# A change to a kernel

A Trainium2 kernel in Tile for eight cores. Each change is traced through the code before it is run; then its result is given, and at the end why.

## The inputs

From the reference program:

~~~python
D_MODEL = 1024
BATCH = 1
SEQ = 1024
DEPTH = 1
N_META = 16
GLA_HEADS = 4
GLA_DK = D_MODEL // 2
GLA_DV = D_MODEL
GLA_DKH = GLA_DK // GLA_HEADS
GLA_DVH = GLA_DV // GLA_HEADS
GLA_RANK = 16
GATE_TAU = 16.0
CHUNK = 64
META_PAD = CHUNK - N_META
CONF_CH = D_MODEL
CONF_K = 31
D_FF = 2816
FFN_K = 3
IN_WIDTHS = (GLA_DK, GLA_DK, GLA_DV, GLA_DV, GLA_RANK, 2 * CONF_CH, D_MODEL, D_MODEL)
N_IN = sum(IN_WIDTHS)
RMS_EPS = 1e-6
LN_EPS = 1e-5
kernel_name = "gla_conformer_gated_hybrid_block"
_drawn_inputs = setup_float32
def setup_float32(seed: int = 0) -> dict:
    key = jax.random.key(0)
    ks = jax.random.split(key, 24)
    nrm = lambda k, shape, s: jax.random.normal(k, shape, jnp.float32) * s
    return {
        "x": nrm(ks[0], (BATCH, SEQ, D_MODEL), 1.0),
        "meta_tokens": nrm(ks[1], (N_META, D_MODEL), 1.0),
        "norm_mix_g": 1.0 + nrm(ks[2], (DEPTH, D_MODEL), 0.02),
        "w_in": nrm(ks[3], (DEPTH, D_MODEL, N_IN), D_MODEL ** -0.5),
        "w_alpha_up": nrm(ks[4], (DEPTH, GLA_RANK, GLA_DK), GLA_RANK ** -0.5),
        "b_alpha": nrm(ks[5], (DEPTH, GLA_DK), 0.1),
        "gla_norm_g": 1.0 + nrm(ks[6], (DEPTH, GLA_DV), 0.02),
        "w_gla_o": nrm(ks[7], (DEPTH, GLA_DV, D_MODEL), GLA_DV ** -0.5),
        "conf_dw_w": nrm(ks[8], (DEPTH, CONF_K, CONF_CH), CONF_K ** -0.5),
        "conf_dw_b": nrm(ks[9], (DEPTH, CONF_CH), 0.02),
        "conf_ln_g": 1.0 + nrm(ks[10], (DEPTH, CONF_CH), 0.02),
        "conf_ln_b": nrm(ks[11], (DEPTH, CONF_CH), 0.02),
        "w_conf_o": nrm(ks[12], (DEPTH, CONF_CH, D_MODEL), CONF_CH ** -0.5),
        "w_out": nrm(ks[13], (DEPTH, D_MODEL, D_MODEL), D_MODEL ** -0.5),
        "norm_ffn_g": 1.0 + nrm(ks[14], (DEPTH, D_MODEL), 0.02),
        "w_up": nrm(ks[15], (DEPTH, D_MODEL, 2 * D_FF), D_MODEL ** -0.5),
        "ffn_dw_w": nrm(ks[16], (DEPTH, FFN_K, D_FF), FFN_K ** -0.5),
        "ffn_dw_b": nrm(ks[17], (DEPTH, D_FF), 0.02),
        "w_down": nrm(ks[18], (DEPTH, D_FF, D_MODEL), D_FF ** -0.5),
        "final_norm_g": 1.0 + nrm(ks[19], (D_MODEL,), 0.02),
    }
def setup_float32(seed=0):
    import zlib
    import numpy as np
    out = dict(_drawn_inputs(seed))
    spreads = {}
    factors = {'norm_mix_g': 3.497,
     'b_alpha': 3.729,
     'gla_norm_g': 8.0,
     'conf_dw_b': 19.407,
     'conf_ln_g': 59.064,
     'conf_ln_b': 64.0,
     'norm_ffn_g': 12.124,
     'ffn_dw_b': 16.78,
     'final_norm_g': 8.046}
    for name, (base, spread) in spreads.items():
        noise = np.random.default_rng([zlib.crc32(name.encode()), seed]).standard_normal(out[name].shape)
        drawn = base * np.exp(spread * noise) if base else spread * noise
        out[name] = __import__('jax').numpy.asarray(drawn.astype(out[name].dtype))
    for name, factor in factors.items():
        out[name] = (out[name] * factor).astype(out[name].dtype)
    return out
def setup_inputs():
    return {k: jnp.asarray(v).astype(jnp.bfloat16) for k, v in setup_float32(0).items()}
~~~

## The kernel

This version passes the check below. Parts that the changes do not touch are left out, as marked.

~~~python
import contextlib
import concourse.bass as bass
from concourse import mybir
BF = mybir.dt.bfloat16
F32 = mybir.dt.float32
AF = mybir.ActivationFunctionType
OP = mybir.AluOpType
PSUM = bass.MemoryType.PSUM
def input_shard_spec():
    return {
        "w_alpha_up": (None, None, ("core_a", "core_b")),
        "b_alpha": (None, ("core_a", "core_b")),
# ... lines 13 to 15 left out
def kernel(tc, ins, outs):
# ... lines 17 to 21 left out
    KT = 8
    L = 1040
    NT = 130
    HT = 65
    pid = nc.sync.partition_id()
    hd = nc.sync.snap(pid >> 1)
    def after(a, b, sync=False, why="order"):
        kind = mybir.DependencyClass.Sync if sync else mybir.DependencyClass.NoSync
        tc.add_manual_dep(a.ins, b.ins.name, mybir.DependencyInfo(kind, mybir.DependencyReason.DATA), reason=why)
    with contextlib.ExitStack() as es:
        const = es.enter_context(tc.tile_pool(name="const", bufs=1))
        work = es.enter_context(tc.tile_pool(name="work", bufs=2))
        wpool = es.enter_context(tc.tile_pool(name="wp", bufs=7))
        pmm = es.enter_context(tc.tile_pool(name="pmm", bufs=4, space=PSUM))
        ptp = es.enter_context(tc.tile_pool(name="ptp", bufs=2, space=PSUM))
        pacc = es.enter_context(tc.tile_pool(name="pacc", bufs=2, space=PSUM))
        dram = es.enter_context(tc.tile_pool(name="dram", bufs=1, space=bass.MemoryType.DRAM))
        def ps_mm(shape, name="mm"):
            return pmm.tile(shape, F32, tag="mm", name=name)
# ... lines 41 to 43 left out
        wtp = const.tile([128, 8, KT, 128], BF, name="wtp", tag="wtp")
# ... lines 45 to 51 left out
        ldx(0)
        ldx(1)
        ldx(2)
        wa = const.tile([128, KT, 32], BF, name="wa")
        nc.vector.memset(wa[:], 0.0)
        nc.sync.dma_start(out=wa[:, :, 0:16], in_=w_in[:, 3072:3088].rearrange("(k p) c -> p k c", p=128))
        wk = tp_w(0, hd * 128 + 512)
        ldx(3)
        wq = tp_w(1, hd * 128)
        ldx(4)
        ldx(5)
        wv = tp_w(2, pid * 128 + 1024)
        ldx(6)
        ldx(7)
        wc2 = tp_w(3, pid * 128 + 3088 + 1024)
        wc1 = tp_w(4, pid * 128 + 3088)
        wgc = tp_w(5, pid * 128 + 6160)
        wr = tp_w(6, pid * 128 + 2048)
        wgg = tp_w(7, pid * 128 + 5136)
        ident = const.tile([128, 128], BF, name="ident")
        nc.gpsimd.memset(ident[:], 1.0)
        nc.gpsimd.affine_select(out=ident[:], in_=ident[:], compare_op=OP.is_equal, fill=0.0, base=0,
                                pattern=[[-1, 128]], channel_multiplier=1)
        mhalf = const.tile([128, 8], F32, name="mhalf")
        nc.gpsimd.memset(mhalf[:], -0.5)
        eps6 = const.tile([128, 1], F32, name="eps6")
        nc.gpsimd.memset(eps6[:], 1e-6)
        one1 = const.tile([128, 1], F32, name="one1")
        nc.gpsimd.memset(one1[:], 1.0)
        wup = const.tile([128, 128], BF, name="wup")
        nc.vector.memset(wup[:], 0.0)
        for g in range(4):
            nc.gpsimd.dma_start(out=wup[32 * g:32 * g + 16, :], in_=ins["w_alpha_up"][0])
        vec2 = const.tile([2, 128], BF, name="vec2")
        nc.gpsimd.dma_start(out=vec2[0:1, :], in_=ins["b_alpha"][:, :])
        nc.gpsimd.dma_start(out=vec2[1:2, :], in_=ins["conf_dw_b"][:, :])
        tri = const.tile([128, 128], BF, name="tri")
        nc.gpsimd.memset(tri[:], 1.0)
        nc.gpsimd.affine_select(out=tri[:], in_=tri[:], compare_op=OP.is_ge, fill=0.0, base=0,
                                pattern=[[1, 128]], channel_multiplier=-1)
        nc.gpsimd.memset(tri[0:64, 64:128], 0.0)
        resm = const.tile([128, L], BF, name="resm")
        nc.vector.memset(resm[:], 1.0)
        nc.vector.memset(resm[:, 0:1], 0.0)
        nc.vector.memset(resm[:, 16::64], 0.0)
        ones = const.tile([128, 128], BF, name="ones")
        nc.vector.memset(ones[:], 1.0)
        cwj = const.tile([36, 4, 128], BF, name="cwj")
        nc.vector.memset(cwj[:], 0.0)
        for s in range(4):
            nc.gpsimd.dma_start(out=cwj[5 - s:36 - s, s, :], in_=ins["conf_dw_w"][0])
        vecs = const.tile([128, 128], BF, name="vecs")
        nc.vector.memset(vecs[:], 0.0)
        r0 = 0
        for nm, rows in (("gla_norm_g", 8), ("conf_ln_g", 8), ("conf_ln_b", 8),
                         ("norm_ffn_g", 8), ("ffn_dw_w", 66), ("ffn_dw_b", 22)):
            src = ins[nm]
            if nm == "ffn_dw_w":
                src = src[0].rearrange("k (m p) -> (k m) p", p=128)
            else:
                src = src[0].rearrange("(m p) -> m p", p=128)
            nc.gpsimd.dma_start(out=vecs[r0:r0 + rows, :], in_=src)
            r0 += rows
        hal = dram.tile([16, 1024], BF, name="hal")
        nc.gpsimd.dma_start(out=hal[0:2, :], in_=ins["meta_tokens"][14:16, :])
        nc.gpsimd.dma_start(out=hal[2:16, :].rearrange("(j t) d -> j t d", t=2),
                            in_=x[0:896, :].rearrange("(j q) d -> j q d", q=128)[:, 126:128, :])
        pre6 = nc.scalar.preload_act_table_set("natural_log_exp_and_others")
        wz = const.tile([128, 512], BF, name="wz", tag="aS")
        nc.vector.memset(wz[:], 0.0)
        wzp = ps_mm([128, 512], name="wzp")
        for i in range(9):
            nc.tensor.matmul(wzp[:], lhsT=wz[:, 0:128], rhs=wz[:], start=True, stop=True)
        pv0 = ptp.tile([128, 8], BF, tag="tp", name="pv0")
        nc.tensor.transpose(pv0[:], vec0[:], ident[0:8, 0:8])
        gmix = const.tile([128, 8], F32, name="gmix")
        nc.vector.tensor_copy(gmix[:], pv0[:])
        pv2 = ptp.tile([128, 2], BF, tag="tp", name="pv2")
        nc.tensor.transpose(pv2[:], vec2[:], ident[0:2, 0:2])
        v2T = const.tile([128, 2], F32, name="v2T")
# ... lines 132 to 175 stand in the diff
        qS = const.tile([128, L], BF, name="qS")
        aS = const.tile([128, L], BF, name="aS", tag="aS")
        gS = const.tile([128, L], F32, name="gS")
        bS = const.tile([128, L], F32, name="bS")
        Eq = const.tile([128, L], BF, name="Eq")
        Ek = const.tile([128, L], BF, name="Ek")
        bm = const.tile([128, 17], F32, name="bm")
        bl = const.tile([128, 17], F32, name="bl")
        T16 = 1.0 / 16.0
        def proj(w, c0, n):
            p = ps_mm([128, 512])
            for k in range(KT):
# ... lines 188 to 200 stand in the diff
            ab = work.tile([128, 400], F32, name="ab")
            nc.scalar.activation(ab[:, 0:n], pz[:, 0:n], AF.Abs, bias=balpha)
            after(nc.scalar.activation(ab[:, 0:n], ab[:, 0:n], AF.Exp, scale=-1.0), pre6)
            nc.scalar.activation(ab[:, 0:n], ab[:, 0:n], AF.Ln, bias=one1[:])
            nc.vector.tensor_sub(gS[:, c0:c0 + n], gS[:, c0:c0 + n], ab[:, 0:n])
            nc.vector.tensor_tensor_scan(out=bS[:, c0:c0 + n], data0=resm[:, c0:c0 + n], data1=gS[:, c0:c0 + n], initial=0.0,
                                         op0=OP.mult, op1=OP.add)
            ca, cb = CH[pi]
            e0 = c0
            if pi == 0:
                nc.gpsimd.tensor_copy(bm[:, 0:1], bS[:, 7:8])
                nc.gpsimd.tensor_copy(bl[:, 0:1], bS[:, 15:16])
                ca, e0 = 1, 16
            nch = cb - ca
            nc.gpsimd.tensor_copy(bm[:, ca:cb], bS[:, e0 + 31:e0 + 64 * nch:64])
# ... lines 216 to 234 stand in the diff
        exps.append(nc.scalar.activation(fs[:, 0:16], fs[:, 0:16], AF.Exp, scale=T16))
        pre18 = nc.scalar.preload_act_table_set("silu_and_others")
        for e in exps:
            after(pre18, e)
        def act18(*a, **kw):
# ... lines 240 to 260 stand in the diff
                c0, n = cols(i)
                nc.tensor.transpose(p[0:n, i - a, :], kS[:, c0:c0 + n], ident[:])
            nc.scalar.copy(kT[0:nn, a:b, :], p[0:nn, 0:b - a, :])
            p = ps_mm([128, 4, 128])
            for i in range(a, b):
                c0, n = cols(i)
# ... lines 267 to 278 stand in the diff
                for j in range(4):
                    i = 1 + 4 * grp + j
                    if 2 * i - 1 + half < 16:
                        nc.tensor.matmul(p[:, j, :], lhsT=kT[64 * half:64 * half + 64, i, :],
                                         rhs=v_sb[64 * half:64 * half + 64, i, :], start=True, stop=True)
# ... lines 284 to 311 stand in the diff
        nc.vector.tensor_copy(vT[:], pv[:])
        ggla = vT[:, 0:8]
        lng = vT[:, 8:16]
        lnb = vT[:, 16:24]
        gffn = vT[:, 24:32]
        fw = vT[:, 32:98].rearrange("p (k m) -> p k m", k=3)
        fb = vT[:, 98:120]
        snd = [const.tile([128, 8, w * NT], BF, name=f"snd{i}") for i, w in enumerate((1, 2, 2))]
        rcv = [const.tile([128, 8, w * NT], BF, name=f"rcv{i}") for i, w in enumerate((1, 2, 2))]
        def a2a(rcv, snd, name):
            with tc.collective(replica_groups=groups, shared_outs=[rcv[:]], sems=1, stream=name) as cc:
# ... lines 323 to 330 stand in the diff
                if pi == 0:
# ... lines 332 to 338 stand in the diff
            for i, rho in enumerate(rhos):
                for d in range(9):
                    for g in range(4):
                        nc.tensor.matmul(p[32 * g:32 * g + 32, 256 * i:256 * i + 260 - lo], lhsT=Wd[:, g, 4 * d + 3 - rho, :],
                                         rhs=Y[:, g, lo + d:260 + d], start=(d == 0), stop=(d == 8))
            for i, rho in enumerate(rhos):
                o = 256 * i
                if lo == 3:
                    nc.scalar.activation(snd[0][:, 0, rho - 2:rho - 1], p[:, 0:1], AF.Identity, bias=cbias)
                    o = 1
                nc.scalar.activation(snd[0][:, :, 2 + rho:NT:4], p[:, o:o + 256].rearrange("p (s t) -> p s t", t=32),
                                     AF.Identity, bias=cbias)
        nc.vector.tensor_copy(snd[0][:, 1:8, 0:2], snd[0][:, 0:7, 128:130])
        a2a(rcv[0], snd[0], "x0")
        gate_proj(wr, snd[1], NT, AF.Silu, 1.0)
        for (a, b) in ((0, 1), (1, 5), (5, 9)):
            p = ps_mm([128, 4, 128])
            for i in range(a, b):
                c0, n = cols(i)
                nc.tensor.matmul(p[:, i - a, 0:n], lhsT=v_sb[0:n, i, :], rhs=scT[0:n, i, 0:n], start=(i == a), stop=(i == 0),
                                 skip_group_check=True)
                if i > 0:
                    for half in (0, 1):
                        c = 1 + 2 * (i - 1) + half
                        nc.tensor.matmul(p[:, i - a, 64 * half:64 * half + 64], lhsT=Sp[:, c, :],
                                         rhs=qS[:, c0 + 64 * half:c0 + 64 * half + 64], start=False, stop=(i == b - 1 and half == 1),
                                         skip_group_check=True)
            if a == 0:
                nc.vector.tensor_copy(snd[1][:, 0, 0:2], p[:, 0, 14:16])
            else:
# ... lines 369 to 376 stand in the diff
                for j in range(2):
                    for n_, k in enumerate(ks):
                        nc.tensor.matmul(p[:, j, h:h + 1], lhsT=sq[:, k, HT * j:HT * j + HT], rhs=ones[:, 0:1],
                                         start=(n_ == 0), stop=(n_ == len(ks) - 1))
            st = work.tile([HT, 2, G], F32, name="st")
# ... lines 382 to 399 stand in the diff
            nc.tensor.matmul(p[:], lhsT=ones[:], rhs=crv[:, k, :], start=(k == 0), stop=(k == KT - 1))
        mu = work.tile([128, NT], F32, name="mu")
        nc.vector.tensor_scalar(out=mu[:], in0=p[:], scalar1=1.0 / 1024, scalar2=None, op0=OP.mult)
        cc_ = const.tile([128, KT, NT], BF, name="cc_", tag="Ek")
        nc.vector.tensor_tensor(out=cc_[:], in0=crv, in1=mu[:].unsqueeze(1).to_broadcast([128, KT, NT]), op=OP.subtract)
# ... lines 405 to 418 stand in the diff
            i = nc.sync.dma_start(out=dst.rearrange("p (k c) -> p k c", k=kt), in_=src.rearrange("(k p) c -> p k c", p=128))
            if len(wdma) >= 2:
                after(i, wdma[-2], sync=True, why="pace")
            wdma.append(i)
        def mat1024(src, name, tile=None):
            parts = []
            for h in range(2):
                t = tile[:, 4096 * h:4096 * h + 4096] if tile is not None else wpool.tile([128, 4096], BF, tag="w", name=f"{name}{h}")[:]
                wload(t, src[:, 512 * h:512 * h + 512], 8, 512)
                parts.append(t.rearrange("p (k c) -> p k c", k=8))
            return lambda m, k: parts[m // 4][:, k, 128 * (m % 4):128 * (m % 4) + 128]
        xo = const.tile([128, 1024], BF, name="xo")
        xh = const.tile([2, 1024], BF, name="xh", tag="mx")
        nc.sync.dma_start(out=xo[:], in_=x[bass.ds(pid * 128, 128), :])
        nc.sync.dma_start(out=xh[:], in_=hal[bass.ds(pid * 2, 2), :])
        gfin = const.tile([128, 1024], BF, name="gfin")
        nc.sync.dma_start(out=gfin[:], in_=ins["final_norm_g"].rearrange("(o d) -> o d", o=1).to_broadcast([128, 1024]))
        wco = mat1024(ins["w_conf_o"][0], "wco")
        wo_t = const.tile([128, 8192], BF, name="wo_t", tag="big")
        wo = mat1024(ins["w_gla_o"][0], "wo", wo_t)
        wout = mat1024(ins["w_out"][0], "wout")
        wu = ins["w_up"][0]
        wups = []
        pair = None
        for j in range(11):
            if 3 <= j < 7:
                if j % 2 == 1:
                    pair = const.tile([128, 8192], BF, name=f"wu{j}", tag=("uT" if j == 5 else "wtp"))
                t = pair[:, 4096 * ((j - 1) % 2):4096 * ((j - 1) % 2) + 4096]
            else:
                t = wpool.tile([128, 4096], BF, tag="w", name=f"wu{j}")[:]
            wload(t[:, 0:2048], wu[:, 256 * j:256 * j + 256], 8, 256)
            wload(t[:, 2048:4096], wu[:, 2816 + 256 * j:2816 + 256 * j + 256], 8, 256)
            wups.append(t.rearrange("p (h k c) -> p h k c", h=2, k=8))
        wd = ins["w_down"][0]
        wds = []
        for j in range(6):
            kts = 4 if j < 5 else 2
            t = wpool.tile([128, 4096], BF, tag="w", name=f"wd{j}")[:]
            wload(t[:, 0:1024 * kts], wd[512 * j:512 * j + 128 * kts, :], kts, 1024)
            wds.append(t.rearrange("p (k c) -> p k c", k=4))
        hT = const.tile([128, KT, NT], BF, name="hT")
        pt = ptp.tile([128, 8, 128], BF, tag="tp", name="pt")
        pt2 = ptp.tile([128, 8, 2], BF, tag="tp", name="pt2")
        for k in range(KT):
            nc.tensor.transpose(pt[:, k, :], xo[:, 128 * k:128 * k + 128], ident[:])
            nc.tensor.transpose(pt2[:, k, :], xh[:, 128 * k:128 * k + 128], ident[0:2, 0:2])
        nc.vector.tensor_copy(hT[:, :, 2:NT], pt[:])
        nc.vector.tensor_copy(hT[:, :, 0:2], pt2[:])
        MG = ((0, 3), (3, 6), (6, 8))
        def big(w, rhs, evac):
            for (a, b) in MG:
                p = ps_mm([128, 3, NT])
                for m in range(a, b):
# ... lines 473 to 495 stand in the diff
            nc.vector.tensor_add(mg[:, a:b, :], mg[:, a:b, :], t[:, 0:b - a, :])
        big(wo, z, ev_gla)
        h1 = const.tile([128, KT, NT], BF, name="h1", tag="qS")
        sq3 = work.tile([128, KT, NT], BF, name="sq")
        def ev_out(a, b, p):
            nc.vector.scalar_tensor_tensor(out=h1[:, a:b, :], in0=p, scalar=0.5, in1=hT[:, a:b, :], op0=OP.mult, op1=OP.add)
# ... lines 502 to 508 stand in the diff
                                           op0=OP.mult, op1=OP.mult)
        act = const.tile([128, 22, 128], BF, name="act", tag="Wd")
        for j in range(11):
            w = wups[j]
            for mm in range(2):
                m = 2 * j + mm
                p = ps_mm([128, 2, NT])
                for h in range(2):
                    for k in range(KT):
                        nc.tensor.matmul(p[:, h, :], lhsT=w[:, h, k, 128 * mm:128 * mm + 128], rhs=u2[:, k, :],
                                         start=(k == 0), stop=(k == KT - 1))
                t = work.tile([128, 128], F32, name="fft", bufs=3)
                nc.scalar.activation(t[:], p[:, 0, 2:130], AF.Identity, scale=fw[:, 2, m:m + 1], bias=fb[:, m:m + 1])
                nc.vector.scalar_tensor_tensor(out=t[:], in0=p[:, 0, 1:129], scalar=fw[:, 1, m:m + 1], in1=t[:], op0=OP.mult, op1=OP.add)
                nc.vector.scalar_tensor_tensor(out=t[:], in0=p[:, 0, 0:128], scalar=fw[:, 0, m:m + 1], in1=t[:], op0=OP.mult, op1=OP.add)
                sl = work.tile([128, 128], BF, name="ffs", bufs=3)
                act18(sl[:], t[:], AF.Silu)
                nc.vector.tensor_mul(act[:, m, :], sl[:], p[:, 1, 2:130])
        po = [pacc.tile([128, 512], F32, tag="acc", name=f"po{h}") for h in range(2)]
        for j in range(6):
            kts = 4 if j < 5 else 2
            w = wds[j]
            for kk in range(kts):
                m = 4 * j + kk
                for h in range(2):
                    nc.tensor.matmul(po[h][:], lhsT=act[:, m, :], rhs=w[:, kk, 512 * h:512 * h + 512], start=(m == 0), stop=False,
                                     skip_group_check=True)
        for k in range(KT):
            nc.tensor.matmul(po[k // 4][:, 128 * (k % 4):128 * (k % 4) + 128], lhsT=h1[:, k, 2:NT], rhs=ident[:], start=False, stop=True,
                             skip_group_check=True)
        sf = work.tile([128, 2], F32, name="sf")
        for h in range(2):
            junk = work.tile([128, 1024], BF, name="junk", bufs=1)
            nc.scalar.activation(junk[:, 0:512], po[h][:], AF.Square, accum_out=sf[:, h:h + 1])
        sf1 = work.tile([128, 1], F32, name="sf1")
        nc.vector.tensor_add(sf1[:], sf[:, 0:1], sf[:, 1:2])
        nc.vector.tensor_scalar(out=sf1[:], in0=sf1[:], scalar1=1.0 / 1024, scalar2=1e-6, op0=OP.mult, op1=OP.add)
        rf = work.tile([128, 1], F32, name="rf")
        nc.gpsimd.tensor_tensor(out=rf[:], in0=sf1[:], in1=mhalf[:, 0:1], op=OP.pow)
        fin = const.tile([128, 1024], BF, name="fin", tag="kT")
        for h in range(2):
            nc.vector.scalar_tensor_tensor(out=fin[:, 512 * h:512 * h + 512], in0=po[h][:], scalar=rf[:], in1=gfin[:, 512 * h:512 * h + 512],
                                           op0=OP.mult, op1=OP.mult)
        every = const.tile([128, 8, 1024], BF, name="every", tag="big")
        with tc.collective(replica_groups=groups, shared_outs=[every[:]], sems=1, stream="out") as cc:
            (rsem,) = cc.sems
            inc = cc.remote_dma_broadcast_einops(every[:], fin[:], remote_sem=rsem, repeat="R p f -> S p R f")
            cc.wait_inc(rsem, inc, acquire=[every[:]])
        nc.sync.dma_start(out=out[0].rearrange("(r p) d -> p r d", p=128), in_=every[:])
~~~

## The check

Each version is built for the chip and then run in the instruction-level simulator with its race detector on. The run must end, and the outputs must be finite and agree with the reference within bounds. A version can fail by a data race, a semaphore race, a deadlock, NaN or inf, wrong values, a read of memory that it has not written, or a refusal by the build. The simulator fills memory that was never written with NaN and refuses most reads of bytes that still belong to an earlier tile. Tile gives a tile its slot at its first write; tiles of one tag take their slots in the order in which the code first writes them, while other ready work may be reordered; a deadlock over slots is found when the kernel is built.

## Change 1, to the kernel above

~~~diff
--- before.py
+++ after.py
@@ -132,44 +132,28 @@
         nc.vector.tensor_copy(v2T[:], pv2[:])
         balpha = v2T[:, 0:1]
         cbias = v2T[:, 1:2]
-        m32 = const.tile([128, 32], BF, name="m32")
-        nc.vector.tensor_add(m32[:], ident[:, 0:32], ident[:, 32:64])
-        nc.vector.tensor_add(m32[:], m32[:], ident[:, 64:96])
-        nc.vector.tensor_add(m32[:], m32[:], ident[:, 96:128])
-        nc.vector.tensor_scalar(out=m32[:], in0=m32[:], scalar1=0.5, scalar2=None, op0=OP.mult)
-        cwg = const.tile([36, 4, 4, 32], BF, name="cwg")
-        nc.gpsimd.tensor_copy(cwg[:], cwj[:].rearrange("q s (g c) -> q g s c", g=4))
-        pw = ptp.tile([128, 4, 36], BF, tag="tp", name="pw")
-        for g in range(4):
-            nc.tensor.transpose(pw[:, g, :], cwg[:, g, :, :].rearrange("q s c -> q (s c)"), ident[0:36, 0:36])
-        wsc = const.tile([128, 4, 36], BF, name="wsc")
-        nc.vector.tensor_copy(wsc[:], pw[:])
-        Wd = const.tile([128, 4, 36, 32], BF, name="Wd", tag="Wd")
-        for g in range(4):
-            nc.gpsimd.tensor_tensor(out=Wd[:, g], in0=wsc[:, g, :].unsqueeze(2).to_broadcast([128, 36, 32]),
-                                    in1=m32[:].unsqueeze(1).to_broadcast([128, 36, 32]), op=OP.mult)
         uT = const.tile([128, KT, L], BF, name="uT", tag="uT")
-        sqs = []
-        for i in range(9):
+        def xtile(i):
             src = meta_sb[:] if i == 0 else x_sb[:, i - 1, :]
             n = 16 if i == 0 else 128
             c0 = 0 if i == 0 else 16 + 128 * (i - 1)
-            ss = work.tile([128, 1], F32, name="ss", bufs=3)
-            junk = work.tile([128, 1024], BF, name="junk", bufs=1)
-            a = nc.scalar.activation(junk[0:n, :], src, AF.Square, accum_out=ss[0:n, :])
-            after(a, pre6)
-            rs = work.tile([128, 1], F32, name="rs", bufs=3)
-            after(nc.scalar.activation(rs[0:n, :], ss[0:n, :], AF.Ln, scale=1.0 / 1024, bias=eps6[0:n, :]), pre6)
-            after(nc.scalar.activation(rs[0:n, :], rs[0:n, :], AF.Exp, scale=-0.5), pre6)
-            xd = work.tile([128, 128], BF, name="xd", bufs=3)
-            nc.vector.tensor_scalar(out=xd[0:n, 0:n], in0=ident[0:n, 0:n], scalar1=rs[0:n, :], scalar2=None, op0=OP.mult)
-            for h in range(2):
-                pt = (ptp, pacc)[h].tile([128, 4, 128], F32, tag=("tp", "acc")[h], name="pt")
-                for k in range(4):
-                    nc.tensor.matmul(pt[:, k, 0:n], lhsT=src[:, 512 * h + 128 * k:512 * h + 128 * k + 128], rhs=xd[0:n, 0:n],
-                                     start=True, stop=True)
-                nc.vector.tensor_tensor(out=uT[:, 4 * h:4 * h + 4, c0:c0 + n], in0=pt[:, :, 0:n],
-                                        in1=gmix[:, 4 * h:4 * h + 4].unsqueeze(2).to_broadcast([128, 4, n]), op=OP.mult)
+            with tc.high_priority():
+                ss = work.tile([128, 1], F32, name="ss", bufs=3)
+                junk = work.tile([128, 1024], BF, name="junk", bufs=1)
+                a = nc.scalar.activation(junk[0:n, :], src, AF.Square, accum_out=ss[0:n, :])
+                after(a, pre6)
+                rs = work.tile([128, 1], F32, name="rs", bufs=3)
+                after(nc.scalar.activation(rs[0:n, :], ss[0:n, :], AF.Ln, scale=1.0 / 1024, bias=eps6[0:n, :]), pre6)
+                after(nc.scalar.activation(rs[0:n, :], rs[0:n, :], AF.Exp, scale=-0.5), pre6)
+                xd = work.tile([128, 128], BF, name="xd", bufs=3)
+                nc.vector.tensor_scalar(out=xd[0:n, 0:n], in0=ident[0:n, 0:n], scalar1=rs[0:n, :], scalar2=None, op0=OP.mult)
+                for h in range(2):
+                    pt = (ptp, pacc)[h].tile([128, 4, 128], F32, tag=("tp", "acc")[h], name="pt")
+                    for k in range(4):
+                        nc.tensor.matmul(pt[:, k, 0:n], lhsT=src[:, 512 * h + 128 * k:512 * h + 128 * k + 128], rhs=xd[0:n, 0:n],
+                                         start=True, stop=True)
+                    nc.vector.tensor_tensor(out=uT[:, 4 * h:4 * h + 4, c0:c0 + n], in0=pt[:, :, 0:n],
+                                            in1=gmix[:, 4 * h:4 * h + 4].unsqueeze(2).to_broadcast([128, 4, n]), op=OP.mult)
         PIECES = [(0, 400), (400, 384), (784, 256)]
         CH = [(0, 7), (7, 13), (13, 17)]
         kS = const.tile([128, L], BF, name="kS")
@@ -188,13 +172,16 @@
                 nc.tensor.matmul(p[:, 0:n], lhsT=w[:, k, :], rhs=uT[:, k, c0:c0 + n], start=(k == 0), stop=(k == KT - 1))
             return p
         exps = []
-        for pi, (c0, n) in enumerate(PIECES):
+        def alpha(pi):
+            c0, n = PIECES[pi]
             p = ps_mm([128, 512])
             for r in range(2):
                 for g in range(4):
                     nc.tensor.matmul(p[32 * g:32 * g + 32, 0:n], lhsT=wa[:, 4 * r + g, :], rhs=uT[:, 4 * r + g, c0:c0 + n],
                                      start=(r == 0), stop=(r == 1))
-            nc.vector.tensor_copy(aS[:, c0:c0 + n], p[:, 0:n])
+            nc.scalar.copy(aS[:, c0:c0 + n], p[:, 0:n])
+        def decay(pi):
+            c0, n = PIECES[pi]
             pz = ps_mm([128, 512])
             nc.tensor.matmul(pz[:, 0:n], lhsT=wup[:], rhs=aS[:, c0:c0 + n], start=True, stop=True)
             nc.vector.tensor_scalar(out=gS[:, c0:c0 + n], in0=pz[:, 0:n], scalar1=balpha, scalar2=0.0, op0=OP.add, op1=OP.min)
@@ -216,19 +203,56 @@
             nc.gpsimd.tensor_copy(bl[:, ca:cb], bS[:, e0 + 63:e0 + 64 * nch:64])
             eS = gS
             if pi == 0:
-                nc.vector.tensor_scalar(out=eS[:, 0:16], in0=bS[:, 0:16], scalar1=bm[:, 0:1], scalar2=None, op0=OP.subtract)
+                nc.vector.tensor_scalar(out=eS[:, 0:16], in0=bS[:, 0:16], scalar1=bS[:, 7:8], scalar2=None, op0=OP.subtract)
             nc.vector.tensor_tensor(out=eS[:, e0:c0 + n].rearrange("p (c t) -> p c t", t=64),
                                     in0=bS[:, e0:c0 + n].rearrange("p (c t) -> p c t", t=64),
-                                    in1=bm[:, ca:cb].unsqueeze(2).to_broadcast([128, nch, 64]), op=OP.subtract)
+                                    in1=bS[:, e0 + 31:e0 + 64 * nch:64].unsqueeze(2).to_broadcast([128, nch, 64]), op=OP.subtract)
             nc.vector.tensor_scalar(out=eS[:, c0:c0 + n], in0=eS[:, c0:c0 + n], scalar1=640.0, scalar2=-640.0, op0=OP.min, op1=OP.max)
             exps.append(nc.scalar.activation(Eq[:, c0:c0 + n], eS[:, c0:c0 + n], AF.Exp, scale=T16))
             exps.append(nc.scalar.activation(Ek[:, c0:c0 + n], eS[:, c0:c0 + n], AF.Exp, scale=-T16))
+        def keys(pi):
+            c0, n = PIECES[pi]
             p = proj(wk, c0, n)
             nc.scalar.copy(kS[:, c0:c0 + n], p[:, 0:n])
+            nc.vector.tensor_mul(kS[:, c0:c0 + n], kS[:, c0:c0 + n], Ek[:, c0:c0 + n])
+        def queries(pi):
+            c0, n = PIECES[pi]
             p = proj(wq, c0, n)
             nc.scalar.mul(qS[:, c0:c0 + n], p[:, 0:n], 128 ** -0.5)
-            nc.vector.tensor_mul(kS[:, c0:c0 + n], kS[:, c0:c0 + n], Ek[:, c0:c0 + n])
             nc.vector.tensor_mul(qS[:, c0:c0 + n], qS[:, c0:c0 + n], Eq[:, c0:c0 + n])
+        v_sb = const.tile([128, 9, 128], BF, name="v_sb")
+        def values(a, b):
+            p = ps_mm([128, 4, 128])
+            for i in range(a, b):
+                n = 16 if i == 0 else 128
+                c0 = 0 if i == 0 else 16 + 128 * (i - 1)
+                for k in range(KT):
+                    nc.tensor.matmul(p[0:n, i - a, :], lhsT=uT[:, k, c0:c0 + n], rhs=wv[:, k, :], start=(k == 0), stop=(k == KT - 1))
+            nn = 16 if a == 0 else 128
+            nc.scalar.copy(v_sb[0:nn, a:b, :], p[0:nn, 0:b - a, :])
+        sched = es.enter_context(contextlib.ExitStack())
+        sched.enter_context(tc.manual_schedule(engines={mybir.EngineType.PE}))
+        for i in range(5):
+            xtile(i)
+        alpha(0)
+        xtile(5)
+        decay(0)
+        keys(0)
+        xtile(6)
+        queries(0)
+        alpha(1)
+        xtile(7)
+        decay(1)
+        keys(1)
+        xtile(8)
+        queries(1)
+        values(0, 1)
+        values(1, 5)
+        alpha(2)
+        keys(2)
+        decay(2)
+        queries(2)
+        values(5, 9)
         fs = const.tile([128, 17], F32, name="fs")
         nc.gpsimd.tensor_sub(fs[:], bl[:], bm[:])
         nc.gpsimd.tensor_add(fs[:, 0:16], fs[:, 0:16], bm[:, 1:17])
@@ -240,21 +264,27 @@
             i = nc.scalar.activation(*a, **kw)
             after(i, pre18)
             return i
-        v_sb = const.tile([128, 9, 128], BF, name="v_sb")
-        for (a, b) in ((0, 1), (1, 5), (5, 9)):
-            p = ps_mm([128, 4, 128])
-            for i in range(a, b):
-                n = 16 if i == 0 else 128
-                c0 = 0 if i == 0 else 16 + 128 * (i - 1)
-                for k in range(KT):
-                    nc.tensor.matmul(p[0:n, i - a, :], lhsT=uT[:, k, c0:c0 + n], rhs=wv[:, k, :], start=(k == 0), stop=(k == KT - 1))
-            nn = 16 if a == 0 else 128
-            nc.vector.tensor_copy(v_sb[0:nn, a:b, :], p[0:nn, 0:b - a, :])
+        m32 = const.tile([128, 32], BF, name="m32")
+        nc.vector.tensor_add(m32[:], ident[:, 0:32], ident[:, 32:64])
+        nc.vector.tensor_add(m32[:], m32[:], ident[:, 64:96])
+        nc.vector.tensor_add(m32[:], m32[:], ident[:, 96:128])
+        nc.vector.tensor_scalar(out=m32[:], in0=m32[:], scalar1=0.5, scalar2=None, op0=OP.mult)
+        cwg = const.tile([36, 4, 4, 32], BF, name="cwg")
+        nc.gpsimd.tensor_copy(cwg[:], cwj[:].rearrange("q s (g c) -> q g s c", g=4))
+        pw = ptp.tile([128, 4, 36], BF, tag="tp", name="pw")
+        for g in range(4):
+            nc.tensor.transpose(pw[:, g, :], cwg[:, g, :, :].rearrange("q s c -> q (s c)"), ident[0:36, 0:36])
+        wsc = const.tile([128, 4, 36], BF, name="wsc")
+        nc.vector.tensor_copy(wsc[:], pw[:])
+        Wd = const.tile([128, 4, 36, 32], BF, name="Wd", tag="Wd")
+        for g in range(4):
+            nc.gpsimd.tensor_tensor(out=Wd[:, g], in0=wsc[:, g, :].unsqueeze(2).to_broadcast([128, 36, 32]),
+                                    in1=m32[:].unsqueeze(1).to_broadcast([128, 36, 32]), op=OP.mult)
         def cols(i):
             return (0, 16) if i == 0 else (16 + 128 * (i - 1), 128)
         kT = const.tile([128, 9, 128], BF, name="kT")
         scT = const.tile([128, 9, 128], BF, name="scT")
-        for (a, b) in ((0, 1), (1, 4), (4, 7), (7, 9)):
+        def scores(a, b):
             nn = 16 if a == 0 else 128
             p = ptp.tile([128, 4, 128], BF, tag="tp", name="kTp")
             for i in range(a, b):
@@ -267,12 +297,29 @@
                 nc.tensor.matmul(p[0:n, i - a, 0:n], lhsT=kS[:, c0:c0 + n], rhs=qS[:, c0:c0 + n], start=True, stop=True)
             nc.vector.tensor_tensor(out=scT[0:nn, a:b, 0:nn], in0=p[0:nn, 0:b - a, 0:nn],
                                     in1=tri[0:nn, 0:nn].unsqueeze(1).to_broadcast([nn, b - a, nn]), op=OP.mult)
-        p0 = ps_mm([128, 128], name="kv0")
-        nc.tensor.matmul(p0[:], lhsT=kT[0:16, 0, :], rhs=v_sb[0:16, 0, :], start=True, stop=True)
-        W = work.tile([128, 128], F32, name="W", bufs=3)
-        nc.vector.tensor_copy(W[:], p0[:])
+        th = const.tile([128, 4, 260], BF, name="th", tag="th")
+        Y = const.tile([128, 4, 268], BF, name="Y")
+        nc.vector.memset(Y[:, :, 0:8], 0.0)
+        def proj4(w, g):
+            p = ps_mm([128, 512])
+            for k in range(KT):
+                for s in range(4):
+                    nc.tensor.matmul(p[32 * s:32 * s + 32, 0:260], lhsT=w[:, k, 32 * g:32 * g + 32], rhs=uT[:, k, s:L:4],
+                                     start=(k == 0), stop=(k == KT - 1))
+            return p
+        def gated(g):
+            p2 = proj4(wc2, g)
+            act18(th[:, g, :], p2[:, 0:260], AF.Tanh, scale=0.5)
+            p1 = proj4(wc1, g)
+            nc.vector.scalar_tensor_tensor(out=Y[:, g, 8:268], in0=th[:, g, :], scalar=1.0, in1=p1[:, 0:260], op0=OP.add, op1=OP.mult)
         Sp = const.tile([128, 17, 128], BF, name="Sp")
-        for grp in (0, 1):
+        Wst = [None]
+        def state0():
+            p0 = ps_mm([128, 128], name="kv0")
+            nc.tensor.matmul(p0[:], lhsT=kT[0:16, 0, :], rhs=v_sb[0:16, 0, :], start=True, stop=True)
+            Wst[0] = work.tile([128, 128], F32, name="W", bufs=3)
+            nc.vector.tensor_copy(Wst[0][:], p0[:])
+        def states(grp):
             kv = []
             for half in (0, 1):
                 p = pacc.tile([128, 4, 128], F32, tag="acc", name="kv")
@@ -284,28 +331,25 @@
                 kv.append(p)
             for j in range(4):
                 for half in (0, 1):
+                    W = Wst[0]
                     c = 2 * (1 + 4 * grp + j) - 1 + half
                     nc.scalar.activation(Sp[:, c, :], W[:], AF.Copy, scale=fs[:, c - 1:c])
                     if c < 16:
                         W2 = work.tile([128, 128], F32, name="W", bufs=3)
                         nc.vector.scalar_tensor_tensor(out=W2[:], in0=W[:], scalar=fs[:, c - 1:c], in1=kv[half][:, j, :],
                                                        op0=OP.mult, op1=OP.add)
-                        W = W2
-        th = const.tile([128, 4, 260], BF, name="th", tag="th")
-        Y = const.tile([128, 4, 268], BF, name="Y")
-        nc.vector.memset(Y[:, :, 0:8], 0.0)
-        def proj4(w, g):
-            p = ps_mm([128, 512])
-            for k in range(KT):
-                for s in range(4):
-                    nc.tensor.matmul(p[32 * s:32 * s + 32, 0:260], lhsT=w[:, k, 32 * g:32 * g + 32], rhs=uT[:, k, s:L:4],
-                                     start=(k == 0), stop=(k == KT - 1))
-            return p
-        for g in range(4):
-            p2 = proj4(wc2, g)
-            act18(th[:, g, :], p2[:, 0:260], AF.Tanh, scale=0.5)
-            p1 = proj4(wc1, g)
-            nc.vector.scalar_tensor_tensor(out=Y[:, g, 8:268], in0=th[:, g, :], scalar=1.0, in1=p1[:, 0:260], op0=OP.add, op1=OP.mult)
+                        Wst[0] = W2
+        gated(0)
+        gated(1)
+        scores(0, 1)
+        scores(1, 4)
+        scores(4, 7)
+        gated(2)
+        scores(7, 9)
+        state0()
+        states(0)
+        gated(3)
+        states(1)
         pv = ptp.tile([128, 128], BF, tag="tp", name="pv")
         nc.tensor.transpose(pv[:], vecs[:], ident[:])
         vT = const.tile([128, 128], F32, name="vT")
@@ -323,8 +367,9 @@
                 (rsem,) = cc.sems
                 inc = cc.remote_dma_broadcast_einops(rcv[:], snd[:], remote_sem=rsem, rearrange="R p S f -> S p R f")
                 cc.wait_inc(rsem, inc, acquire=[rcv[:]])
-        def gate_proj(w, dst, o, func, scale):
-            for pi, (c0, n) in enumerate(((14, 386), (400, 384), (784, 256))):
+        def gate_proj(w, dst, o, func, scale, pieces=(0, 1, 2)):
+            for pi in pieces:
+                c0, n = ((14, 386), (400, 384), (784, 256))[pi]
                 p = proj(w, c0, n)
                 a, b = ((0, 3), (3, 6), (6, 8))[pi]
                 lo = 0
@@ -332,7 +377,8 @@
                     act18(dst[:, 0, o:o + 2], p[:, 0:2], func, scale=scale)
                     lo = 2
                 act18(dst[:, a:b, o + 2:o + NT], p[:, lo:n].rearrange("p (s t) -> p s t", t=128), func, scale=scale)
-            nc.vector.tensor_copy(dst[:, 1:8, o:o + 2], dst[:, 0:7, o + 128:o + 130])
+            if 2 in pieces:
+                nc.vector.tensor_copy(dst[:, 1:8, o:o + 2], dst[:, 0:7, o + 128:o + 130])
         for rhos in ((0, 1), (2,), (3,)):
             p = ps_mm([128, 512])
             lo = 4 if rhos[0] < 2 else 3
@@ -369,8 +415,7 @@
                 nc.vector.tensor_copy(snd[1][:, a - 1:b - 1, 2:NT], p[:])
         nc.vector.tensor_copy(snd[1][:, 1:8, 0:2], snd[1][:, 0:7, 128:130])
         a2a(rcv[1], snd[1], "x1")
-        gate_proj(wgc, snd[2], 0, AF.Tanh, 0.5)
-        def rstd(sq, groups_of_k, dim, eps, dst):
+        def rstd_sum(sq, groups_of_k, dim, eps):
             G = len(groups_of_k)
             p = ps_mm([HT, 2, G])
             for h, ks in enumerate(groups_of_k):
@@ -382,18 +427,19 @@
             nc.vector.tensor_scalar(out=st[:], in0=p[:], scalar1=1.0 / dim, scalar2=eps, op0=OP.mult, op1=OP.add)
             nc.gpsimd.tensor_tensor(out=st[:], in0=st[:], in1=mhalf[0:HT, 0:2 * G].rearrange("p (j h) -> p j h", j=2), op=OP.pow)
             dg = work.tile([HT, G, 2, HT], BF, name="dg")
-            pb = ps_mm([128, G * 2 * HT] if G == 1 else [128, 512])
             for h in range(G):
                 nc.vector.tensor_tensor(out=dg[:, h], in0=ident[0:HT, 0:HT].unsqueeze(1).to_broadcast([HT, 2, HT]),
                                         in1=st[:, :, h:h + 1].to_broadcast([HT, 2, HT]), op=OP.mult)
-            for h in range(G):
-                if h % 2 == 0 and h > 0:
-                    pb = ps_mm([128, 512])
-                nc.tensor.matmul(pb[:, NT * (h % 2):NT * (h % 2) + NT], lhsT=ones[0:HT, :], rhs=dg[:, h].rearrange("p j t -> p (j t)"),
-                                 start=True, stop=True)
-                if h % 2 == 1 or G == 1:
-                    w_ = min(G, 2)
-                    nc.vector.tensor_copy(dst[:, h + 1 - w_:h + 1, :], pb[:, 0:w_ * NT].rearrange("p (h t) -> p h t", h=w_))
+            return dg
+        def rstd_bcast(dg, G, dst):
+            for h0 in range(0, G, 2):
+                w_ = min(2, G - h0)
+                pb = ps_mm([128, 512])
+                for i in range(w_):
+                    nc.tensor.matmul(pb[:, NT * i:NT * i + NT], lhsT=ones[0:HT, :], rhs=dg[:, h0 + i].rearrange("p j t -> p (j t)"),
+                                     start=True, stop=True)
+                nc.vector.tensor_copy(dst[:, h0:h0 + w_, :], pb[:, 0:w_ * NT].rearrange("p (h t) -> p h t", h=w_))
+        gate_proj(wgc, snd[2], 0, AF.Tanh, 0.5, (0,))
         crv = rcv[0][:]
         p = ps_mm([128, NT])
         for k in range(KT):
@@ -405,14 +451,27 @@
         sq2 = work.tile([128, KT, NT], BF, name="sq")
         nc.vector.tensor_mul(sq2[:], cc_[:], cc_[:])
         rln = work.tile([128, 1, NT], BF, name="rln")
-        rstd(sq2, [range(8)], 1024.0, 1e-5, rln)
+        gate_proj(wgc, snd[2], 0, AF.Tanh, 0.5, (1, 2))
+        dln = rstd_sum(sq2, [range(8)], 1024.0, 1e-5)
+        gate_proj(wgg, snd[2], NT, AF.Tanh, 0.5, (0,))
+        rstd_bcast(dln, 1, rln)
         sc_ = const.tile([128, KT, NT], BF, name="sc_", tag="th")
         for q4 in range(2):
             s4 = slice(4 * q4, 4 * q4 + 4)
             nc.vector.tensor_tensor(out=cc_[:, s4, :], in0=cc_[:, s4, :], in1=rln[:].to_broadcast([128, 4, NT]), op=OP.mult)
             for k in range(4 * q4, 4 * q4 + 4):
                 act18(sc_[:, k, :], cc_[:, k, :], AF.Silu, scale=lng[:, k:k + 1], bias=lnb[:, k:k + 1])
-        gate_proj(wgg, snd[2], NT, AF.Tanh, 0.5)
+        gate_proj(wgg, snd[2], NT, AF.Tanh, 0.5, (1,))
+        rrv = rcv[1][:, :, NT:2 * NT]
+        rg = const.tile([128, KT, NT], BF, name="rg", tag="Eq")
+        nc.vector.tensor_tensor(out=rg[:], in0=rrv, in1=ggla.unsqueeze(2).to_broadcast([128, KT, NT]), op=OP.mult)
+        orv = rcv[1][:, :, 0:NT]
+        sq = work.tile([128, KT, NT], BF, name="sq")
+        nc.vector.tensor_mul(sq[:], orv, orv)
+        z = const.tile([128, KT, NT], BF, name="z", tag="kS")
+        nc.vector.tensor_mul(z[:], orv, rg[:])
+        dgl = rstd_sum(sq, [(2 * h, 2 * h + 1) for h in range(4)], 256.0, 1e-6)
+        gate_proj(wgg, snd[2], NT, AF.Tanh, 0.5, (2,))
         a2a(rcv[2], snd[2], "x2")
         wdma = []
         def wload(dst, src, kt, n):
@@ -473,23 +532,16 @@
                     for k in range(KT):
                         nc.tensor.matmul(p[:, m - a, :], lhsT=w(m, k), rhs=rhs[:, k, :], start=(k == 0), stop=(k == KT - 1))
                 evac(a, b, p[:, 0:b - a, :])
-        rrv = rcv[1][:, :, NT:2 * NT]
-        tcf = rcv[2][:, :, 0:NT]
-        rg = const.tile([128, KT, NT], BF, name="rg", tag="Eq")
-        nc.vector.tensor_tensor(out=rg[:], in0=rrv, in1=ggla.unsqueeze(2).to_broadcast([128, KT, NT]), op=OP.mult)
-        orv = rcv[1][:, :, 0:NT]
-        sq = work.tile([128, KT, NT], BF, name="sq")
-        nc.vector.tensor_mul(sq[:], orv, orv)
-        z = const.tile([128, KT, NT], BF, name="z", tag="kS")
-        nc.vector.tensor_mul(z[:], orv, rg[:])
         rog = const.tile([128, 4, NT], BF, name="rog")
-        rstd(sq, [(2 * h, 2 * h + 1) for h in range(4)], 256.0, 1e-6, rog)
+        rstd_bcast(dgl, 4, rog)
         nc.vector.tensor_tensor(out=z[:].rearrange("p (h s) t -> p h s t", s=2), in0=z[:].rearrange("p (h s) t -> p h s t", s=2),
                                 in1=rog[:].unsqueeze(2).to_broadcast([128, 4, 2, NT]), op=OP.mult)
+        tcf = rcv[2][:, :, 0:NT]
         tg = rcv[2][:, :, NT:2 * NT]
         mg = const.tile([128, KT, NT], BF, name="mg", tag="aS")
         big(wco, sc_, lambda a, b, p: nc.vector.scalar_tensor_tensor(out=mg[:, a:b, :], in0=tcf[:, a:b, :], scalar=1.0, in1=p,
                                                                      op0=OP.add, op1=OP.mult))
+        sched.close()
         def ev_gla(a, b, p):
             t = work.tile([128, 3, NT], BF, name="cft")
             nc.vector.scalar_tensor_tensor(out=t[:, 0:b - a, :], in0=tg[:, a:b, :], scalar=1.0, in1=p, op0=OP.add, op1=OP.mult)
@@ -502,7 +554,7 @@
             nc.vector.tensor_mul(sq3[:, a:b, :], h1[:, a:b, :], h1[:, a:b, :])
         big(wout, mg, ev_out)
         rff = work.tile([128, 1, NT], BF, name="rln")
-        rstd(sq3, [range(8)], 1024.0, 1e-6, rff)
+        rstd_bcast(rstd_sum(sq3, [range(8)], 1024.0, 1e-6), 1, rff)
         u2 = const.tile([128, KT, NT], BF, name="u2", tag="resm")
         for k in range(KT):
             nc.vector.scalar_tensor_tensor(out=u2[:, k, :], in0=h1[:, k, :], scalar=gffn[:, k:k + 1], in1=rff[:, 0, :],
~~~

### Trace

1. The hunks, in order.
 - m32, cwg, pw, wsc and Wd move down. The input-norm loop becomes `xtile(i)` inside `tc.high_priority()` (tags ss, junk, rs, xd, tp, acc; writes uT).
 - The piece loop splits into `alpha`, `decay`, `keys` and `queries`. The aS evacuation moves to the Scalar engine.
 - The shift operand of eS becomes bS instead of bm. `values(a, b)` is new and writes v_sb. `manual_schedule` covers PE, and an explicit call list follows.
 - Wd is built after pre18, and `scores` becomes a function.
 - `gated`, `state0` and `states` become functions, with W carried in `Wst[0]`.
 - `gate_proj` gains `pieces`.
 - `rstd` splits into `rstd_sum` and `rstd_bcast`. The rg, sq and z work moves ahead of a2a "x2". `sched.close()` follows the first `big`.

2. xtile. i=0 uses n=16 and c0=0; i=4 uses c0=400; i=8 uses c0=912 and ends at 1040. Each trip takes one tp bank and one acc bank, [128,4,128] fp32 = 2048 bytes, and both are read by `nc.vector.tensor_tensor` into uT. Does any piece read uT before it is written? `alpha(0)` reads 0..399 after tiles 0..4, which cover up to 527. `alpha(1)` reads 400..783 after tiles 5 and 6, which reach 783. `alpha(2)` reads up to 1039 after xtile(8). The columns are covered in code order, so this closes.

3. The aS copy and the bS operands. ScalarE may read PSUM and write SBUF, so `nc.scalar.copy(aS...)` is legal. For piece 0, e0=16 and nch=6: `bS[:, 47:400:64]` gives 47, 111, ..., 367, six columns. These are the same values that bm[:, 1:7] receives. For piece 2, e0=784 and nch=4: columns 815, 879, 943, 1007. All are written by the scan that stands earlier in the same `decay`. The values agree with the old operand. bm and bl are still written for fs, which is computed after all three `decay` calls.

4. Who writes Eq and Ek before `keys` and `queries` read them? The writers are both in `decay`: `exps.append(nc.scalar.activation(Eq[:, c0:c0 + n], ...` and `exps.append(nc.scalar.activation(Ek[:, c0:c0 + n], ...`. The reader of Ek is in `keys`: `nc.vector.tensor_mul(kS[:, c0:c0 + n], kS[:, c0:c0 + n], Ek[:, c0:c0 + n])`. The reader of Eq is in `queries`.
 - Trip 0: alpha(0), decay(0), keys(0), queries(0). Ek[0:400] is written, then read.
 - Trip 1: alpha(1), decay(1), keys(1), queries(1). Ek[400:784] is written, then read.
 - Trip 2: the list reads `alpha(2)`, `keys(2)`, `decay(2)`, `queries(2)`. keys(2) multiplies by Ek[784:1040] before decay(2) has been traced.

5. Does anything else order or fill Ek[784:1040]? Tile derives dependencies from accesses in the order in which the code makes them. The read in keys(2) therefore finds no earlier writer, and the later activation in decay(2) becomes a write that waits for that read. No memset of Ek is printed. Ek is the first printed tile of its const tag; `cc_` takes tag "Ek" only much later. The tile does hold a slot, because decay(0) wrote part of it. The manual schedule pins PE only and does not change the dataflow. The 256 columns of Ek are thus read with no written value, on every schedule.

6. What follows from it: kS[:, 784:1040] becomes a product with NaN-filled bytes. From there it goes into the transposes in `scores(4, 7)` and `scores(7, 9)` (tile i=7 starts at column 784), then into scT, kT and the states of the last chunks. Nothing repairs kS afterwards; decay(2) writes only Eq and Ek. In queries(2) the Eq read stands after decay(2), so qS is sound.

7. PE order and slots, as a deadlock question. With PE in code order, are the four mm slots enough? `gated` evacuates each mm bank with an activation or a vector operation. `scores` uses one tp tile and one mm tile, each read at once. `states(0)` holds two acc tiles until its j loop ends, and `states(1)` waits for them through chain steps that read only W, fs and those acc tiles. W rotates over three slots with two live. In code order each release depends on earlier instructions only, so no cycle is visible.

8. Wd. It is written after the `decay` calls and before its reader, the convolution loop. pw takes a tp slot between the xtile and kTp tiles and is freed by the wsc copy. Tag "Wd" passes to act later, after the convolution. This closes.

9. state0 and states. `Wst[0]` is set in state0 before states(0). scores(7, 9) precedes state0, so kT and v_sb are written in code order, apart from the NaN of step 6. Sp[:, c] runs from c=1 to 16, with 8 steps per group, as before.

10. rstd_sum and rstd_bcast. For G=4, h0=0 and 2 with w_=2: two matmuls into columns 0..129 and 130..259, each with start=True and no accumulation, then a copy into dst[:, 0:2] and dst[:, 2:4]. For G=1, w_=1. Tag dg has two slots: dln, dgl, then the third for sq3 once dln is long released. Tag sq likewise holds sq2, sq and sq3.

11. gate_proj pieces. For wgc, (0,) then (1, 2); for wgg, (0,), (1,), (2,). The halo copy runs only with piece 2, after all eight slabs are written, and before a2a "x2". The rcv[1] reads stand after a2a "x1", whose wait acquires rcv[1]. All cores send x1 before needing it, so no cross-core cycle shows.

12. Weighing. The only fault found is the one of steps 4 and 5, certain and early: VectorE reads 256 columns of Ek that nothing has written. NaN in the outputs would be the consequence, but the read itself comes first. The forecast is a failure by a read of never-written memory, with NaN as the nearest alternative name.

Verdict before the run: it reads memory that it has not written, or goes out of bounds (chance of passing: 3 in 100).

### Result

The version read memory that it had not written, or went out of bounds.

~~~text
concourse.bass_interp.WorkerFailure: Worker process crashed during simulation: 1 (exit code 1), 2 (exit code 1), 3 (exit code 1), 4 (exit code 1), 5 (exit code 1), 6 (exit code 1), 7 (exit code 1), 8 (exit code 1)
Worker 1 raised RuntimeError: Attempt to read data for sbuf tensor Ek_214 (id: 32) accessed memory that's uninitialized
(The other workers' errors are in this exception's `raised`, and on stderr.)
~~~

## Trying a fix

Steps 4 and 5 of the trace found this fault: `keys(2)` stands before `decay(2)` in the call list. The message's tensor `Ek_214` is the tile Ek, whose columns 784 to 1039 that call multiplies into kS before any activation has written them.

~~~diff
--- before.py
+++ after.py
@@ -250,6 +250,6 @@
         values(1, 5)
         alpha(2)
+        decay(2)
         keys(2)
-        decay(2)
         queries(2)
         values(5, 9)
~~~

With `decay(2)` before `keys(2)`, the activation into Ek[:, 784:1040] precedes its reader, as in the first two pieces; the Eq reader still follows too. The mm tiles keep the same number and are each evacuated within their own call. The remaining risk is a fault hidden behind the early crash, in the Tensor engine's pinned order around the collectives or in the split `rstd`, where the trace found none. Chance of passing: 88 in 100.

The patched version passed the check.

The passing run confirms that the call order was the fault, and it showed no second one; the patched version was not run on a chip. The patch cures the fault with the order that the data needs. It gives up one overlap: the projection matmuls of `keys(2)` no longer stand between the aS copy and the matmul in `decay(2)`. Moving only the kS multiply behind `decay(2)` would keep it, but that was not run.

## Why change 1 failed

A read takes its writer from program order: Tile records accesses as the code makes them, so a write traced later only waits for the read, and no schedule can put it first. Before the change, one loop body traced both Exps ahead of the multiply for every piece. A chip would be harmed too: kS would be multiplied by whatever bytes stood there, with nothing restoring it (not run).

The trace in hindsight. The forecast was right, and by the real cause. Steps 4 and 5 decided it.

Step 6 is false where it says the bad columns go "into the transposes in `scores(4, 7)` and `scores(7, 9)`". Tiles 4, 5 and 6 cover columns 400 to 783, and tile 7 starts at 784, so of the two calls only `scores(7, 9)` reads them. The step is also false where it says that decay(2) "writes only Eq and Ek": it also writes gS, bS, bm, bl, its PSUM tile pz and its work tile ab. None of these is kS, so kS is still not repaired.

The trace named no second fault, and the patched version showed none. Step 5 spoke of printed lines only, as lines of the kernel are left out; the failing run bears it out. The build settles the slot question of step 7: a deadlock over slots is found when the kernel is built, and the failing version, with the same `gated`, `scores` and `states` order, was built and reached the simulator.

To carry over. When a loop body is split into functions called from an explicit list, check for each piece that the call which writes a buffer stands before the call which reads it; Tile takes the order from the list, so a swapped pair reads unwritten columns, or the older values where something wrote them before.
